# A change to a kernel

A Trainium2 kernel in Tile for eight cores. Each change is traced through the code before it is run; then its result is given, and at the end why.

## The reference

~~~python
import math
import jax, jax.numpy as jnp
from jax import lax
import numpy as np
D_MODEL = 1024
BATCH = 1
SEQ = 512
DEPTH = 2
CHUNK = 64
EPS = 1e-6
ROPE_THETA = 10000.0
A_WIDTH = 512
A_GROUPS = 4
A_GROUP_DIM = A_WIDTH // A_GROUPS
A_BLOCK = 128
B_HEADS = 4
B_HEAD_DIM = 128
B_WIDTH = B_HEADS * B_HEAD_DIM
IDX_HEADS = 8
IDX_DIM = 64
TOPK_MAX = 256
Q_BLOCK = 128
SPLIT_SIZES = (A_WIDTH, A_WIDTH, A_WIDTH,
               B_WIDTH, B_WIDTH, B_WIDTH, B_WIDTH,
               IDX_HEADS * IDX_DIM, IDX_DIM, IDX_HEADS,
               D_MODEL, D_MODEL)
IN_WIDTH = sum(SPLIT_SIZES)
kernel_name = "hybrid_gmlp_dsa_gated_trunk"
def rms_norm(x, g):
    x32 = x.astype(jnp.float32)
    y = x32 * lax.rsqrt(jnp.mean(x32 * x32, axis=-1, keepdims=True) + EPS)
    return (y * g.astype(jnp.float32)).astype(x.dtype)
def layer_norm(x, g, b):
    x32 = x.astype(jnp.float32)
    mu = jnp.mean(x32, axis=-1, keepdims=True)
    xc = x32 - mu
    y = xc * lax.rsqrt(jnp.mean(xc * xc, axis=-1, keepdims=True) + EPS)
    return (y * g.astype(jnp.float32) + b.astype(jnp.float32)).astype(x.dtype)
def rope_tables(s, dim, dtype):
    pos = jnp.arange(s, dtype=jnp.float32)
    inv = ROPE_THETA ** (-jnp.arange(0, dim, 2, dtype=jnp.float32) / dim)
    ang = pos[:, None] * inv[None, :]
    return jnp.cos(ang).astype(dtype), jnp.sin(ang).astype(dtype)
def apply_rope(x, cos, sin):
    x1, x2 = jnp.split(x, 2, axis=-1)
    c = cos[:, None, :]
    s = sin[:, None, :]
    return jnp.concatenate([x1 * c - x2 * s, x1 * s + x2 * c], axis=-1)
def split_columns(proj):
    points = []
    acc = 0
    for size in SPLIT_SIZES[:-1]:
        acc += size
        points.append(acc)
    return jnp.split(proj, points, axis=-1)
def spatial_gating_branch(u, v, z, ws, bs, ln_g, ln_b):
    b, s, _ = u.shape
    v = layer_norm(v, ln_g, ln_b)
    chunk_id = jnp.arange(A_BLOCK) // CHUNK
    mask = chunk_id[None, :] <= chunk_id[:, None]
    w = jnp.where(mask[None], ws, jnp.zeros_like(ws))
    vb = v.reshape(b, s // A_BLOCK, A_BLOCK, A_GROUPS, A_GROUP_DIM)
    mixed = jnp.einsum('gij,bnjgc->bnigc', w, vb) + bs.T[:, :, None]
    return u * mixed.reshape(b, s, A_WIDTH) * jax.nn.silu(z)
def sparse_attention_branch(q, k, v, qi, ki, wi, topk):
    b, s, h, dh = q.shape
    nb = s // Q_BLOCK
    key_chunk = jnp.arange(s) // CHUNK
    ki32 = ki.astype(jnp.float32)
    gather = jax.vmap(lambda arr, ix: arr[ix])
    att_scale = B_HEAD_DIM ** -0.5
    idx_scale = (IDX_DIM ** -0.5) * (IDX_HEADS ** -0.5)
    def block(args):
        n, qb, qib, wib = args
        q_chunk = (n * Q_BLOCK + jnp.arange(Q_BLOCK)) // CHUNK
        admissible = key_chunk[None, :] <= q_chunk[:, None]
        logits = jnp.einsum('bqhd,bsd->bqhs', qib.astype(jnp.float32), ki32)
        score = jnp.einsum('bqh,bqhs->bqs', wib.astype(jnp.float32), jax.nn.relu(logits)) * idx_scale
        score = jnp.where(admissible[None], score, -jnp.inf)
        _, idx = lax.top_k(score, topk)
        valid = key_chunk[idx] <= q_chunk[None, :, None]
        kg = gather(k, idx)
        vg = gather(v, idx)
        att = jnp.einsum('bqhd,bqkhd->bqhk', qb, kg).astype(jnp.float32) * att_scale
        att = jnp.where(valid[:, :, None, :], att, -jnp.inf)
        p = jax.nn.softmax(att, axis=-1).astype(v.dtype)
        return jnp.einsum('bqhk,bqkhd->bqhd', p, vg)
    to_blocks = lambda t: jnp.moveaxis(t.reshape((b, nb, Q_BLOCK) + t.shape[2:]), 1, 0)
    out = lax.map(block, (jnp.arange(nb), to_blocks(q), to_blocks(qi), to_blocks(wi)))
    return jnp.moveaxis(out, 0, 1).reshape(b, s, h * dh)
def setup_float32(seed: int = 0) -> dict:
    key = jax.random.key(0)
    ks = jax.random.split(key, 16)
    f32 = jnp.float32
    nrm = lambda k, shape, scale: jax.random.normal(k, shape, f32) * scale
    return {
        "x": jax.random.normal(ks[0], (BATCH, SEQ, D_MODEL), f32),
        "norm_g": 1.0 + nrm(ks[1], (DEPTH, D_MODEL), 0.02),
        "w_in": nrm(ks[2], (DEPTH, D_MODEL, IN_WIDTH), D_MODEL ** -0.5),
        "gate_b": nrm(ks[3], (DEPTH, 2, D_MODEL), 0.02),
        "a_ln_g": 1.0 + nrm(ks[4], (DEPTH, A_WIDTH), 0.02),
        "a_ln_b": nrm(ks[5], (DEPTH, A_WIDTH), 0.02),
        "a_ws": nrm(ks[6], (DEPTH, A_GROUPS, A_BLOCK, A_BLOCK), A_BLOCK ** -0.5),
        "a_bs": 1.0 + nrm(ks[7], (DEPTH, A_GROUPS, A_BLOCK), 0.02),
        "q_norm_g": 1.0 + nrm(ks[8], (DEPTH, B_HEAD_DIM), 0.02),
        "k_norm_g": 1.0 + nrm(ks[9], (DEPTH, B_HEAD_DIM), 0.02),
        "w_oa": nrm(ks[10], (DEPTH, A_WIDTH, D_MODEL), A_WIDTH ** -0.5),
        "w_ob": nrm(ks[11], (DEPTH, B_WIDTH, D_MODEL), B_WIDTH ** -0.5),
        "w_out": nrm(ks[12], (DEPTH, D_MODEL, D_MODEL), D_MODEL ** -0.5),
    }
def reference_float32(x, norm_g, w_in, gate_b, a_ln_g, a_ln_b, a_ws, a_bs, q_norm_g, k_norm_g,
              w_oa, w_ob, w_out):
    b, s, _ = x.shape
    topk = min(TOPK_MAX, s // 4)
    cos_q, sin_q = rope_tables(s, B_HEAD_DIM, x.dtype)
    cos_i, sin_i = rope_tables(s, IDX_DIM, x.dtype)
    for l in range(DEPTH):
        h = rms_norm(x, norm_g[l])
        proj = jnp.einsum('bsd,de->bse', h, w_in[l])
        (a_u, a_v, a_z, b_q, b_k, b_v, b_z, i_q, i_k, i_w, g_a, g_b) = split_columns(proj)
        y_a = spatial_gating_branch(jax.nn.gelu(a_u), jax.nn.gelu(a_v), a_z,
                                    a_ws[l], a_bs[l], a_ln_g[l], a_ln_b[l])
        q = apply_rope(rms_norm(b_q.reshape(b, s, B_HEADS, B_HEAD_DIM), q_norm_g[l]), cos_q, sin_q)
        k = apply_rope(rms_norm(b_k.reshape(b, s, B_HEADS, B_HEAD_DIM), k_norm_g[l]), cos_q, sin_q)
        v = b_v.reshape(b, s, B_HEADS, B_HEAD_DIM)
        qi = apply_rope(i_q.reshape(b, s, IDX_HEADS, IDX_DIM), cos_i, sin_i)
        ki = apply_rope(i_k[:, :, None, :], cos_i, sin_i)[:, :, 0, :]
        att = sparse_attention_branch(q, k, v, qi, ki, i_w, topk)
        y_b = att * jax.nn.silu(b_z)
        o_a = jnp.einsum('bse,ed->bsd', y_a, w_oa[l])
        o_b = jnp.einsum('bse,ed->bsd', y_b, w_ob[l])
        merged = jax.nn.sigmoid(g_a + gate_b[l, 0]) * o_a + jax.nn.sigmoid(g_b + gate_b[l, 1]) * o_b
        x = x + jnp.einsum('bsd,de->bse', merged, w_out[l])
    return x
_drawn_inputs = setup_float32
def setup_float32(seed=0):
    import zlib
    import numpy as np
    out = dict(_drawn_inputs(seed))
    spreads = {}
    factors = {'norm_g': 3.473,
     'gate_b': 8.0,
     'a_ln_g': 8.0,
     'a_ln_b': 8.0,
     'a_bs': 8.0,
     'q_norm_g': 8.0,
     'k_norm_g': 8.0}
    for name, (base, spread) in spreads.items():
        noise = np.random.default_rng([zlib.crc32(name.encode()), seed]).standard_normal(out[name].shape)
        drawn = base * np.exp(spread * noise) if base else spread * noise
        out[name] = __import__('jax').numpy.asarray(drawn.astype(out[name].dtype))
    for name, factor in factors.items():
        out[name] = (out[name] * factor).astype(out[name].dtype)
    return out
def setup_inputs():
    return {k: jnp.asarray(v).astype(jnp.bfloat16) for k, v in setup_float32(0).items()}
def reference(**inputs):
    out = reference_float32(**{k: v.astype(jnp.float32) for k, v in inputs.items()})
    return jax.tree.map(lambda v: v.astype(jnp.bfloat16), out)
~~~

## The kernel

This version passes the check below. Parts that the changes do not touch are left out, as marked.

~~~python
import numpy as np
import ml_dtypes
import concourse.bass as bass
from concourse import mybir
AF = mybir.ActivationFunctionType
ALU = mybir.AluOpType
AX = mybir.AxisListType
BF = mybir.dt.bfloat16
F16 = mybir.dt.float16
F32 = mybir.dt.float32
EPS = 1e-6
NEG = -1.0e30
# ... lines 13 to 19 left out
def _tables():
# ... lines 21 to 33 left out
    for c in range(8):
        rows = slice(64 * c, 64 * c + 64)
        core[c, :, 0:64] = ci[rows, :][:, f].T
        core[c, :, 64:128] = si[rows, :][:, f].T * sgn[:, None]
# ... lines 38 to 55 left out
class InOrder:
    def __init__(self, tc, eng):
        self.tc, self.eng, self.last = tc, eng, None
    def chain(self, ins):
        if self.last is not None:
# ... lines 61 to 69 left out
def after(tc, later, earlier, kind=mybir.DependencyClass.Sync):
    reason = mybir.DependencyReason.DATA if kind == mybir.DependencyClass.Sync else mybir.DependencyReason.SCHED_ONLY
    tc.add_manual_dep(later, earlier.name, mybir.DependencyInfo(kind, reason))
def kernel(tc, ins, outs):
# ... lines 74 to 83 left out
    V, A, G, T, S = (InOrder(tc, e) for e in (nc.vector, nc.scalar, nc.gpsimd, nc.tensor, nc.sync))
    with tc.sbuf_pool(name="sb", bufs=1) as sb, tc.sbuf_pool(name="wk", bufs=1) as wk, tc.psum_pool(name="ps", bufs=8) as ps:
        def bank(shape, dt=F32, tag="t"):
            return ps.tile(shape, dt, name="bk_" + tag, tag=tag, bufs={"c": 4, "t": 3, "s": 1}[tag])
        def st(shape, dt, name):
            return sb.tile(shape, dt, name=name)
        def bc(ap, shape):
            return ap.to_broadcast(shape)
        G_ = [None]
        def load(t, src):
            i = S.dma_start(out=t, in_=src)
            if G_[0] is not None:
# ... lines 96 to 104 left out
        c16 = st([128, 256], F16, "c16")
# ... lines 106 to 108 left out
        def weights(l):
# ... lines 110 to 115 left out
            def cols(key, col, n, name=None, o=0, tot=None, ks=slice(0, 8)):
                t = tile(key, [128, 8, tot or n], name)
                load(t[:, ks, o:o + n], w[128 * ks.start:128 * ks.stop, col].rearrange(rows, p=128))
            for h in range(2):
                yield lambda h=h: cols("idx", slice(C_IQ, C_IQ + 584), 584, ks=slice(4 * h, 4 * h + 4))
# ... lines 121 to 134 left out
                load(t[:, 0, :], ins["q_norm_g"][l].partition_broadcast(128))
                load(t[:, 1, :], ins["k_norm_g"][l].partition_broadcast(128))
                if l == 0:
                    load(rq[:], rq_t[:, :].rearrange("p (a n d) -> p a n d", a=2, n=4))
            yield small
            yield lambda: cols("uz", bass.ds(pid * 128 + (pid // 4) * 512, 128), 128)
            yield lambda: cols("g", bass.ds(pid * 256 + C_GA, 256), 256)
            yield lambda: cols("bz", bass.ds(pid * 64 + C_BZ, 64), 64)
            def small2():
                t = tile("ws", [64, 4, 128])
                load(t[:], ins["a_ws"][l, :, bass.ds((pid % 2) * 64, 64), :].rearrange("g i j -> i g j"))
                t = tile("row", [1, 768])
                load(t[:, 0:512], ins["a_ln_b"][l:l + 1, :])
                load(t[:, 512:768].rearrange("o (g i) -> o g i", g=4), ins["a_bs"][l:l + 1, :, bass.ds((pid % 2) * 64, 64)])
            yield small2
            def ow(key, a, b, n):
                t = tile(key, [128, n, 1024], f"{key}{l}")
                load(t[:, a:b, :], ins[key][l, 128 * a:128 * b, :].rearrange(rows, p=128))
            for h in range(2):
                yield lambda h=h: ow("w_oa", 2 * h, 2 * h + 2, 4)
            yield lambda: ow("w_out", 0, 2, 8)
            for h in range(2):
                yield lambda h=h: ow("w_ob", 2 * h, 2 * h + 2, 4)
            for h in range(1, 4):
                yield lambda h=h: ow("w_out", 2 * h, 2 * h + 2, 8)
        todo = [*weights(0), *weights(1)]
        def pump(n, gate):
            G_[0] = gate.ins if isinstance(gate, bass.BassInstruction) else gate
            for _ in range(n):
                if todo:
                    todo.pop(0)()
        pump(5, None)
        eyeb, selb, onesb = cbf[:, 0:128], cbf[:, 128:384], cbf[:, 384:512]
        eye16, perm16 = c16[:, 0:128], c16[:, 128:256]
        ones32 = st([64, 128], F32, "ones32")
        V.memset(ones32[:], 1.0)
        mhalf = st([128, 4], F32, "mhalf")
        V.memset(mhalf[:], -0.5)
        warm = st([128, 512], BF, "warm")
        V.memset(warm[:], 1.0)
        def heat(dst, n):
            for _ in range(n):
                T.matmul(dst, lhsT=warm[:, 0:128], rhs=warm[:], start=True, stop=True, skip_group_check=True)
        hb = bank([128, 512], tag="s")
        heat(hb[:], 5)
        xT = st([128, 8, 64], F32, "xT")
        pb = bank([128, 8, 64], BF, tag="c")
        for k in range(8):
            T.transpose(pb[:, k, :], xn[:, k * 128:k * 128 + 128], eyeb[0:64, 0:64])
        for hf in range(2):
            V.tensor_copy(xT[:, 4 * hf:4 * hf + 4, :], pb[:, 4 * hf:4 * hf + 4, :])
        pv = bank([128, 28], BF)
        vecT = st([128, 24], F32, "vecT")
        T.transpose(pv[:, 0:16], vec[0:16, :], eyeb[0:16, 0:16])
        V.tensor_copy(vecT[:, 0:16], pv[:, 0:16])
        gbh = st([128, 4], F32, "gbh")
        yA = st([128, 8, 512], BF, "yA")
        for l in range(2):
            d = W[l]
            def wt(shape, dt, name):
                return wk.tile(shape, dt, name=name)
            kiT = wt([128, 8, 64], F16, "kiT")
            hA = wt([128, 8, 512], F16, "hA")
            vA = wt([128, 8, 512], F16, "vA")
            qA = wt([128, 8, 512], F16, "qA")
            gA = wt([128, 8, 256], F16, "gA")
            shared = [kiT[:], hA[:], vA[:], qA[:], gA[:]] + ([yA[:]] if l else [])
            with tc.collective(replica_groups=GROUPS, shared_outs=shared, sems=len(shared)) as cc:
                def send(i, dst, src, pat):
                    n0 = len(nc.cur_bb.bb.instructions)
                    inc = cc.remote_dma_broadcast_einops(dst[:], src, remote_sem=cc.sems[i], **pat)
                    trig = [t for t in nc.cur_bb.bb.instructions[n0:] if "Trigger" in type(t).__name__][-1]
                    G.chain(trig)
                    cc.wait_inc(cc.sems[i], inc, acquire=[dst[:]])
                    return trig
                GATHER = dict(repeat="R p f -> S p R f")
                sq = wt([128, 8, 64], BF, "sq")
                for hf in range(2):
                    A.activation(out=sq[:, 4 * hf:4 * hf + 4, :], in_=xT[:, 4 * hf:4 * hf + 4, :], func=AF.Square)
                xg = wt([128, 8, 64], F32, "xg")
# ... lines 215 to 225 stand in the diff
                G.tensor_tensor(out=rstd[:], in0=ms[:], in1=mhalf[0:64, 0:1], op=ALU.pow)
                dg = wt([64, 64], F32, "dg")
# ... lines 228 to 260 stand in the diff
                for dst, src, o in ((t1, pi, 0), (t2, pir, 64)):
                    V.tensor_tensor(out=dst[:, 0:4, :], in0=src[:, 0:256].rearrange("p (b i) -> p b i", b=4), in1=bc(core[:, o:o + 64].unsqueeze(1), [128, 4, 64]), op=ALU.mult)
                V.tensor_tensor(out=qk16[:, 0:4, :], in0=t1[:, 0:4, :], in1=t2[:, 0:4, :], op=ALU.add)
                hA4 = hA[:].rearrange("p r (k i) -> p r k i", k=8)
                iw = wt([128, 8], F32, "iw")
                A.copy(iw[:], pi[:, 256:264])
                wd = wt([128, 8, 128], F16, "wd")
                for h in range(8):
                    if h % 2:
                        V.tensor_scalar(out=wd[:, h, :], in0=eye16, scalar1=iw[:, h:h + 1], scalar2=None, op0=ALU.mult)
                    else:
                        A.activation(out=wd[:, h, :], in_=eye16, func=AF.Copy, scale=iw[:, h:h + 1])
                if l == 0:
# ... lines 274 to 280 stand in the diff
                    for r in rs:
# ... lines 282 to 291 stand in the diff
                    s = hs[0] % 2
                    for j, h in enumerate(hs):
                        for kh in range(2):
                            T.matmul(psc[64 * kh:64 * kh + 64, j, :], lhsT=qk16[64 * s:64 * s + 64, h // 2, :],
                                     rhs=kiT[64 * s:64 * s + 64, 4 * kh:4 * kh + 4, :], start=True, stop=True)
                    if bi % 2 == 0:
                        irl = A.activation(out=rl[:, 2 * bi:2 * bi + 2, :], in_=psc[:], func=AF.Relu)
                    else:
                        irl = V.tensor_scalar(out=rl[:, 2 * bi:2 * bi + 2, :], in0=psc[:], scalar1=0.0, scalar2=None, op0=ALU.max)
                for bi in range(4):
                    for j in range(2):
                        T.matmul(pS[:], lhsT=wd[:, order[bi][j], :], rhs=rl[:, 2 * bi + j, :], start=False, stop=(bi == 3 and j == 1))
                if l == 0:
                    pump(3, irl)
                m8 = wt([128, 128], F32, "m8")
                sw = wt([128, 128], F32, "sw")
                cur = wt([128, 256], F32, "cur")
                def rounds():
                    for r in range(16):
                        src = pS if r == 0 else cur
                        im = V.max(out=m8[:, 8 * r:8 * r + 8], in_=src[:])
                        if r < 15:
                            V.match_replace(out=cur[:], in_to_replace=m8[:, 8 * r:8 * r + 8], in_values=src[:], imm_value=GONE)
                        if r == 14:
                            for o in range(2):
                                A.copy(sw[64 * o:64 * o + 64, 0:120], m8[64 - 64 * o:128 - 64 * o, 0:120])
                        yield im
                top = rounds()
                def topk(n):
                    for _ in range(n):
                        im = next(top)
                    return im
                junk1 = wt([128, 1], F32, "junk1")
                A.activation(out=junk1[:], in_=mhalf[:, 0:1], func=AF.Gelu_apprx_tanh)
                gs = wt([128, 128], F32, "gs")
                gt = wt([128, 128], F32, "gt")
                G.tensor_scalar(out=gt[:], in0=d["qkg"][:, 0, :], scalar1=core[:, 129:130], scalar2=None, op0=ALU.mult)
                G.tensor_scalar(out=gs[:], in0=d["qkg"][:, 1, :], scalar1=core[:, 130:131], scalar2=None, op0=ALU.mult)
                G.tensor_tensor(out=gs[:], in0=gs[:], in1=gt[:], op=ALU.add)
                G.tensor_scalar(out=gt[:, 0:64], in0=gs[:, 64:128], scalar1=-1.0, scalar2=None, op0=ALU.mult)
                rg = wt([128, 2, 4, 2, 64], F32, "rg")
# ... lines 333 to 364 stand in the diff
                            T.matmul(pg[:], lhsT=lt, rhs=hA4[:, :, k, :], start=(k == 0), stop=(k == 7))
                    else:
                        for k in range(8):
                            for hf in range(2):
                                T.matmul(pg[64 * hf:64 * hf + 64], lhsT=d["bz"][:, k, :], rhs=hA4[:, :, k, :], start=(k == 0), stop=(k == 7))
                    if a < 2:
                        A.activation(out=gu[:, :, a, :], in_=pg[:], func=AF.Tanh, bias=gbh[:, 2 * l + a:2 * l + a + 1], scale=0.5)
                    else:
                        A.copy(gu[:, :, a, :], pg[:])
                pw = bank([128, 4, 64], BF)
                for g in range(4):
                    T.transpose(pw[:, g, :], d["ws"][:, g, :], eyeb[0:64, 0:64])
                wT = wt([128, 4, 64], BF, "wT")
                A.activation(out=wT[:], in_=pw[:], func=AF.Copy, scale=core[:, 128:129])
                gate(2)
                psr = bank([1, 256])
                T.matmul(psr[:], lhsT=onesb[:, 0:1], rhs=wT[:].rearrange("p g i -> p (g i)"), start=True, stop=True)
                srow = wt([1, 256], F16, "srow")
                A.copy(srow[:], psr[:])
                gate(0)
                pB = bank([128, 4, 64])
                for g in range(4):
                    T.matmul(pB[:, g, :], lhsT=d["row"][:, 128 * g:128 * g + 128], rhs=srow[:, 64 * g:64 * g + 64], start=True, stop=False)
# ... lines 388 to 408 stand in the diff
                topk(1)
                mv = wt([128, 2], F32, "mv")
                V.bn_aggr(out=mv[:], in_=bst[:])
                vr = wt([128, 2], F32, "vr")
                G.tensor_scalar(out=vr[:, 0:1], in0=mv[:, 1:2], scalar1=EPS, scalar2=None, op0=ALU.add)
                G.tensor_tensor(out=vr[:, 1:2], in0=vr[:, 0:1], in1=mhalf[:, 0:1], op=ALU.pow)
                topk(2)
                vn = wt([128, 4, 128], F16, "vn")
                V.tensor_scalar(out=vn[:], in0=vg[:], scalar1=mv[:, 0:1], scalar2=vr[:, 1:2], op0=ALU.subtract, op1=ALU.mult)
                qo = wt([128, 4, 64], F16, "qo")
                A.copy(qo[:], qA[:, 0:4, bass.ds(pida * 64, 64)])
                px = bank([128, 512], tag="c")
                px3 = px[:].rearrange("p (b i) -> p b i", b=8)
                L = [bank([128, 512], tag="c") for _ in range(2)]
                for hp in range(2):
                    for j in range(2):
                        T.matmul(L[hp][64 * j:64 * j + 64, :], lhsT=qo[:, 2 * hp + j, :], rhs=qA[:, 4 + 2 * hp + j, :], start=True, stop=False, skip_group_check=True)
                pm = bank([128, 4, 64])
                for g in range(4):
                    T.matmul(pm[:, g, :], lhsT=vn[:, g, :], rhs=wT[:, g, :], start=True, stop=True)
                ug = wt([128, 4, 64], F32, "ug")
                A.activation(out=ug[:], in_=gv[:, 0:4, 2, :], func=AF.Gelu_apprx_tanh)
# ... lines 431 to 439 stand in the diff
                    A.activation(out=zs[o], in_=gv[o, hf::2, 3, :], func=AF.Tanh, scale=0.5)
                for hf in range(2):
                    o = slice(64 * hf, 64 * hf + 64)
# ... lines 443 to 453 stand in the diff
                V.scalar_tensor_tensor(out=mm[:], in0=m8[:], scalar=NEGT, in1=sw[:, ::-1], op0=ALU.max, op1=ALU.max)
                thr = wt([128, 1], F32, "thr")
# ... lines 456 to 462 stand in the diff
                nb = wt([128, 2], F32, "nb")
                zz = wt([128, 2], F32, "zz")
                rz = wt([128, 2], F32, "rz")
                ya = wt([128, 4, 64], F16, "ya")
                poa = bank([128, 8, 64])
                m1 = wt([128, 8, 64], F16, "m1")
                xh = wt([128, 8, 64], F16, "xh")
                def outp(m, last, kk):
                    if l == 0:
                        for b in range(8):
                            for k in kk:
                                T.matmul(px3[:, b, :], lhsT=d["w_out"][:, k, 128 * b:128 * b + 128], rhs=m[:, k, :], start=(not last and b == 0 and k == 0), stop=(last and k == 7), skip_group_check=True)
                        return
                    for k in kk:
                        for hf in range(2):
                            o = slice(64 * hf, 64 * hf + 64)
                            T.matmul(px[o, :], lhsT=m[:, k, :], rhs=d["w_out"][:, k, 512 * hf:512 * hf + 512], start=(not last and k == 0), stop=(last and k == 7), skip_group_check=True)
                    if not last and kk[-1] == 7:
                        for hf in range(2):
# ... lines 482 to 500 stand in the diff
                    o = slice(4 * hf, 4 * hf + 4)
                    return V.scalar_tensor_tensor(out=dst[:, o, :].rearrange("p (r j) i -> p r j i", j=2), in0=gv[:, 4 * a + 2 * hf:4 * a + 2 * hf + 2, 0:2, :], scalar=1.0,
                                                  in1=p[:, o, :].rearrange("p (r j) i -> p r j i", j=2), op0=ALU.add, op1=ALU.mult)
                rzb = [bank([128, 128]) for _ in range(2)]
                dz = wt([128, 2, 128], F16, "dz")
                PT = wt([128, 2, 4, 128], F16, "PT")
                po = bank([128, 4, 64], tag="c")
                for hp in range(2):
                    V.reciprocal(out=rz[:, hp:hp + 1], in_=zz[:, hp:hp + 1])
                    V.tensor_scalar(out=dz[:, hp, :], in0=eyeb, scalar1=rz[:, hp:hp + 1], scalar2=None, op0=ALU.mult)
                    pt = bank([128, 4, 128], F16)
# ... lines 512 to 524 stand in the diff
                        for n in range(4):
                            T.matmul(po[:, h, :], lhsT=vA4[:, 4 + h, n, :], rhs=PT[:, hp, n, 64 * j:64 * j + 64], start=(n == 0), stop=(n == 3))
                outp(m1, False, range(4, 8))
                yb = wt([128, 4, 64], F16, "yb")
                iyb = V.scalar_tensor_tensor(out=yb[:], in0=po[:], scalar=1.0 / 32, in1=zs[:], op0=ALU.mult, op1=ALU.mult)
                pump(4, imb)
                pob = bank([128, 8, 64], tag="c")
                for b in range(8):
                    for k in range(4):
                        T.matmul(pob[:, b, :], lhsT=d["w_ob"][:, k, 128 * b:128 * b + 128], rhs=yb[:, k, :], start=(k == 0), stop=(k == 3))
                m2 = wt([128, 8, 64], F16, "m2")
                for hf in range(2):
                    im2 = gated(m2, pob, 1, hf)
                    outp(m2, True, range(4 * hf, 4 * hf + 4))
                pump(3, iyb)
                if l == 0:
                    pump(3, im2)
                    x1 = st([128, 8, 64], F32, "x1T")
                    for hf in range(2):
                        o = slice(4 * hf, 4 * hf + 4)
                        V.scalar_tensor_tensor(out=x1[:, o, :], in0=px3[:, o, :], scalar=8.0, in1=xT[:, o, :], op0=ALU.mult, op1=ALU.add)
                    xT = x1
                else:
                    yo = wt([128, 512], BF, "yo")
                    V.tensor_scalar(out=yo[:], in0=px[:], scalar1=8.0, scalar2=None, op0=ALU.mult)
                    send(5, yA, yo[:], GATHER)
        for hf in range(2):
            S.dma_start(out=out[0, :, 512 * hf:512 * hf + 512].rearrange("(r i) c -> i r c", r=8), in_=yA[64 * hf:64 * hf + 64, :, :])
~~~

## The check

Each version is built for the chip and then run in the instruction-level simulator with its race detector on. The run must end, and the outputs must be finite and agree with the reference within bounds. A version can fail by a data race, a semaphore race, a deadlock, NaN or inf, wrong values, a read of memory that it has not written, or a refusal by the build. The simulator fills memory that was never written with NaN and refuses most reads of bytes that still belong to an earlier tile. Tile gives a tile its slot at its first write; tiles of one tag take their slots in the order in which the code first writes them, while other ready work may be reordered; a deadlock over slots is found when the kernel is built.

## Change 1, to the kernel above

~~~diff
--- before.py
+++ after.py
@@ -215,11 +215,11 @@
                 V.tensor_tensor(out=xg[:], in0=xT[:], in1=bc(vecT[:, 8 * l:8 * l + 8].unsqueeze(2), [128, 8, 64]), op=ALU.mult)
                 if l:
                     hb = bank([128, 512], tag="s")
-                heat(hb[:], 4)
+                heat(hb[:], 3 if l else 4)
                 pss = bank([64, 1], tag="c")
                 for k in range(8):
                     T.matmul(pss[:], lhsT=sq[:, k, :], rhs=onesb[:, 0:1], start=(k == 0), stop=(k == 7))
-                heat(hb[:], 3)
+                heat(hb[:], 2)
                 ms = wt([64, 1], F32, "ms")
                 V.tensor_scalar(out=ms[:], in0=pss[:], scalar1=1.0 / 1024, scalar2=EPS, op0=ALU.mult, op1=ALU.add)
                 rstd = wt([64, 1], F32, "rstd")
@@ -228,33 +228,36 @@
                 V.tensor_scalar(out=dg[:], in0=eyeb[0:64, 0:64], scalar1=rstd[:], scalar2=None, op0=ALU.mult)
                 prs = bank([128, 64], tag="c")
                 T.matmul(prs[:], lhsT=ones32[:], rhs=dg[:], start=True, stop=True)
-                heat(hb[:], 3)
+                heat(hb[:], 2)
                 hT = wt([128, 8, 64], F16, "hT")
-                ih = V.tensor_tensor(out=hT[:], in0=xg[:], in1=bc(prs[:].unsqueeze(1), [128, 8, 64]), op=ALU.mult)
-                send(1, hA, hT[:].rearrange("p k i -> p (k i)"), GATHER)
+                for hf in range(2):
+                    o = slice(4 * hf, 4 * hf + 4)
+                    V.tensor_tensor(out=hT[:, o, :], in0=xg[:, o, :], in1=bc(prs[:].unsqueeze(1), [128, 4, 64]), op=ALU.mult)
                 wi = d["idx"]
                 pk = bank([128, 64], tag="c")
                 pi = bank([128, 264], tag="c")
                 for s in range(2):
                     for k in range(8):
                         T.matmul(pk[64 * s:64 * s + 64, :], lhsT=wi[:, k, 512:576], rhs=hT[:, k, :], start=(k == 0), stop=(k == 7))
-                for b in range(4):
-                    for k in range(8):
-                        T.matmul(pi[:, 64 * b:64 * b + 64], lhsT=wi[:, k, 128 * b:128 * b + 128], rhs=hT[:, k, :], start=(k == 0), stop=(k == 7))
-                for s in range(2):
-                    for k in range(8):
-                        T.matmul(pi[64 * s:64 * s + 64, 256:264], lhsT=hT[:, k, :], rhs=wi[:, k, 576:584], start=(k == 0), stop=(k == 7))
                 xi = wt([128, 320], F16, "xi")
                 t1 = wt([128, 5, 64], F32, "t1")
                 t2 = wt([128, 5, 64], F32, "t2")
                 qk16 = wt([128, 5, 64], F16, "qk16")
+                pkr = bank([128, 64], tag="c")
                 A.copy(xi[:, 256:320], pk[:])
-                pkr = bank([128, 64], tag="c")
-                T.matmul(pkr[:], lhsT=perm16, rhs=xi[:, 256:320], start=True, stop=True)
                 V.tensor_tensor(out=t1[:, 4, :], in0=pk[:], in1=core[:, 0:64], op=ALU.mult)
+                for b in range(4):
+                    for k in range(8):
+                        T.matmul(pi[:, 64 * b:64 * b + 64], lhsT=wi[:, k, 128 * b:128 * b + 128], rhs=hT[:, k, :], start=(k == 0), stop=(k == 7))
+                    if b == 0:
+                        T.matmul(pkr[:], lhsT=perm16, rhs=xi[:, 256:320], start=True, stop=True)
                 V.tensor_tensor(out=t2[:, 4, :], in0=pkr[:], in1=core[:, 64:128], op=ALU.mult)
                 iki = V.tensor_tensor(out=qk16[:, 4, :], in0=t1[:, 4, :], in1=t2[:, 4, :], op=ALU.add)
                 send(0, kiT, qk16[:, 4, :], GATHER)
+                ih = send(1, hA, hT[:].rearrange("p k i -> p (k i)"), GATHER)
+                for s in range(2):
+                    for k in range(8):
+                        T.matmul(pi[64 * s:64 * s + 64, 256:264], lhsT=hT[:, k, :], rhs=wi[:, k, 576:584], start=(k == 0), stop=(k == 7))
                 A.copy(xi[:, 0:256], pi[:, 0:256])
                 pir = bank([128, 256], tag="c")
                 T.matmul(pir[:], lhsT=perm16, rhs=xi[:, 0:256], start=True, stop=True)
@@ -274,7 +277,7 @@
                     T.transpose(pv[:, 16:28], gbr[:], eyeb[0:12, 0:12])
                     V.tensor_copy(vecT[:, 16:24], pv[:, 16:24])
                     V.tensor_scalar(out=gbh[:], in0=pv[:, 24:28], scalar1=0.5, scalar2=None, op0=ALU.mult)
-                    pump(5, iki)
+                    pump(5, ih)
                 pq = bank([128, 4, 128])
                 pvv = bank([128, 4, 128])
                 def vqproj(dst, o, rs):
@@ -282,10 +285,11 @@
                         p0 = 64 * (r % 2)
                         for k in range(8):
                             T.matmul(dst[p0:p0 + 64, r // 2, :], lhsT=hA4[:, r, k, :], rhs=d["vq"][:, k, o:o + 128], start=(k == 0), stop=(k == 7))
-                vqproj(pq, 128, range(3))
                 order = [(0, 2), (1, 3), (4, 6), (5, 7)]
                 rl = wt([128, 8, 256], F16, "rl")
-                pS = bank([128, 256], tag="s")
+                pS2 = bank([128, 512], tag="s")
+                pS = pS2[:, 0:256]
+                heat(pS2[:], 4)
                 T.matmul(pS[:], lhsT=eyeb, rhs=adm[:], start=True, stop=False)
                 for bi, hs in enumerate(order):
                     psc = bank([128, 2, 256], tag="c")
@@ -333,32 +337,31 @@
                 G.tensor_tensor(out=rg[:, 0], in0=bc(rq[:, 0].unsqueeze(2), [128, 4, 2, 64]), in1=bc(gs[:].rearrange("p (t d) -> p t d", t=2).unsqueeze(1), [128, 4, 2, 64]), op=ALU.mult)
                 for t, src in enumerate((gt, gs)):
                     G.tensor_tensor(out=rg[:, 1, :, t, :], in0=rq[:, 1], in1=bc(src[:, 0:64].unsqueeze(1), [128, 4, 64]), op=ALU.mult)
-                vqproj(pq, 128, range(3, 8))
+                vqproj(pq, 128, range(8))
                 vqproj(pvv, 0, range(8))
+                xq = wt([128, 4, 2, 64], F32, "xq")
+                A.copy(xq[:].rearrange("p n t d -> p n (t d)"), pq[:])
                 ss4 = wt([128, 4], F32, "ss4")
                 junk = wt([128, 128], F32, "junk")
                 for n in range(4):
                     A.activation(out=junk[:], in_=pq[:, n, :], func=AF.Square, accum_out=ss4[:, n:n + 1])
+                u1 = wt([128, 4, 2, 64], F16, "u1")
+                u2 = wt([128, 4, 2, 64], F16, "u2")
+                rs4 = wt([128, 4], F32, "rs4")
+                G.tensor_tensor(out=u1[:], in0=xq[:], in1=rg[:, 0], op=ALU.mult)
                 G.tensor_scalar(out=ss4[:], in0=ss4[:], scalar1=1.0 / 128, scalar2=EPS, op0=ALU.mult, op1=ALU.add)
-                rs4 = wt([128, 4], F32, "rs4")
                 G.tensor_tensor(out=rs4[:], in0=ss4[:], in1=mhalf[:], op=ALU.pow)
                 vme = wt([128, 4, 128], F16, "vme")
                 A.copy(vme[:], pvv[:])
                 iv = send(2, vA, vme[:].rearrange("p n c -> p (n c)"), GATHER)
-                pump(2, iv)
-                xq = wt([128, 4, 2, 64], F32, "xq")
-                for n in range(4):
-                    A.activation(out=xq[:, n, :, :].rearrange("p t d -> p (t d)"), in_=pq[:, n, :], func=AF.Copy, scale=rs4[:, n:n + 1])
-                u1 = wt([128, 4, 2, 64], F32, "u1")
-                u2 = wt([128, 4, 2, 64], F32, "u2")
-                G.tensor_tensor(out=u1[:], in0=xq[:], in1=rg[:, 0], op=ALU.mult)
                 for t in range(2):
                     G.tensor_tensor(out=u2[:, :, t, :], in0=xq[:, :, 1 - t, :], in1=rg[:, 1, :, t, :], op=ALU.mult)
-                qn = wt([128, 4, 128], F16, "qn")
-                G.tensor_tensor(out=qn[:], in0=u1[:].rearrange("p n t d -> p n (t d)"), in1=u2[:].rearrange("p n t d -> p n (t d)"), op=ALU.add)
+                dq = wt([128, 4, 128], F16, "dq")
+                for n in range(4):
+                    A.activation(out=dq[:, n, :], in_=eye16, func=AF.Copy, scale=rs4[:, n:n + 1])
                 gu = wt([128, 8, 4, 64], F16, "gu")
                 def gate(a):
-                    pg = bank([128, 8, 64])
+                    pg = bank([128, 8, 64], tag="c")
                     if a < 3:
                         for k in range(8):
                             lt = d["g"][:, k, 128 * a:128 * a + 128] if a < 2 else d["uz"][:, k, :]
@@ -388,21 +391,22 @@
                     T.matmul(pB[:, g, :], lhsT=onesb[0:1, :], rhs=d["row"][:, 512 + 64 * g:576 + 64 * g], start=False, stop=True)
                 Bt = wt([128, 4, 64], F32, "Bt")
                 A.copy(Bt[:], pB[:])
-                gate(1)
-                ptq = bank([128, 512], F16)
+                ptq = bank([128, 4, 128])
                 for n in range(4):
-                    T.transpose(ptq[:, 128 * n:128 * n + 128], qn[:, n, :], eye16)
+                    for u in (u1, u2):
+                        T.matmul(ptq[:, n, :], lhsT=u[:, n].rearrange("p t d -> p (t d)"), rhs=dq[:, n, :], start=(u is u1), stop=(u is u2))
                 qT = wt([128, 512], F16, "qT")
-                A.copy(qT[:], ptq[:])
-                send(3, qA, qT[:], GATHER)
+                A.copy(qT[:], ptq[:].rearrange("p n d -> p (n d)"))
+                iq = send(3, qA, qT[:], GATHER)
+                pump(1, iq)
                 vA4 = vA[:].rearrange("p r (n c) -> p r n c", n=4)
+                gv = gA[:].rearrange("p r (a i) -> p r a i", a=4)
                 vg = wt([128, 4, 128], F32, "vg")
                 A.activation(out=vg[:], in_=vA4[:, 0:4, bass.ds(pida // 2, 1), :].rearrange("p r o c -> p r (o c)"), func=AF.Gelu_apprx_tanh)
+                gate(1)
                 gate(3)
                 ig = send(4, gA, gu[:].rearrange("p s a i -> p s (a i)"), dict(rearrange="R p S f -> S p R f"))
-                pump(3, ig)
-                vA4 = vA[:].rearrange("p r (n c) -> p r n c", n=4)
-                gv = gA[:].rearrange("p r (a i) -> p r a i", a=4)
+                pump(4, ig)
                 topk(11)
                 bst = wt([128, 6], F32, "bst")
                 V.bn_stats(out=bst[:], in_=vg[:].rearrange("p g c -> p (g c)"))
@@ -431,9 +435,6 @@
                 zt = wt([128, 4, 64], F32, "zt")
                 A.activation(out=zt[:], in_=gv[:, 4:8, 2, :], func=AF.Tanh, scale=0.5)
                 usz = wt([128, 4, 64], F32, "usz")
-                G.tensor_tensor(out=usz[:], in0=zt[:], in1=gv[:, 4:8, 2, :], op=ALU.mult)
-                G.tensor_tensor(out=usz[:], in0=usz[:], in1=gv[:, 4:8, 2, :], op=ALU.add)
-                G.tensor_tensor(out=usz[:], in0=usz[:], in1=ug[:], op=ALU.mult)
                 zs = wt([128, 4, 64], F32, "zs")
                 for hf in range(2):
                     o = slice(64 * hf, 64 * hf + 64)
@@ -443,11 +444,13 @@
                     G.tensor_tensor(out=zt[o], in0=zs[o], in1=gv[o, hf::2, 3, :], op=ALU.mult)
                     G.tensor_tensor(out=zs[o], in0=zt[o], in1=gv[o, hf::2, 3, :], op=ALU.add)
                 topk(1)
+                V.scalar_tensor_tensor(out=usz[:], in0=zt[:], scalar=1.0, in1=gv[:, 4:8, 2, :], op0=ALU.add, op1=ALU.mult)
                 mix = wt([128, 4, 64], F32, "mix")
                 for g in range(4):
                     V.scalar_tensor_tensor(out=mix[:, g, :], in0=pm[:, g, :], scalar=vecT[:, 16 + 4 * l + g:17 + 4 * l + g], in1=Bt[:, g, :], op0=ALU.mult, op1=ALU.add)
                     if g == 1:
                         im = topk(1)
+                V.tensor_tensor(out=usz[:], in0=usz[:], in1=ug[:], op=ALU.mult)
                 for o in range(2):
                     V.tensor_copy(sw[64 * o:64 * o + 64, 120:128], m8[64 - 64 * o:128 - 64 * o, 120:128])
                 mm = wt([128, 128], F32, "mm")
@@ -456,7 +459,7 @@
                 V.tensor_reduce(out=thr[:], in_=mm[:], axis=AX.X, op=ALU.min)
                 mb = wt([128, 256], BF, "mb")
                 imb = V.tensor_scalar(out=mb[:], in0=pS[:], scalar1=thr[:], scalar2=NEG, op0=ALU.is_lt, op1=ALU.mult)
-                pump(4, imb)
+                pump(1, imb)
                 sc = 128 ** -0.5
                 P = wt([128, 2, 512], F16, "P")
                 mx = wt([128, 2], F32, "mx")
@@ -482,19 +485,18 @@
                             o = slice(64 * hf, 64 * hf + 64)
                             for k in range(4):
                                 T.matmul(px[o, 128 * k:128 * k + 128], lhsT=xh[:, 4 * hf + k, :], rhs=eye16, start=False, stop=False, skip_group_check=True)
-                heat(px[:], 12)
+                heat(px[:], 6)
                 for hp in range(2):
                     for kh in range(2):
                         T.matmul(L[hp][:, 256 * kh:256 * kh + 256], lhsT=selb[:, 128 * kh:128 * kh + 128], rhs=mb[:], start=False, stop=(kh == 1), skip_group_check=True)
+                V.scalar_tensor_tensor(out=ya[:], in0=mix[:], scalar=1.0 / 32, in1=usz[:], op0=ALU.mult, op1=ALU.mult)
+                for b in range(8):
+                    for k in range(4):
+                        T.matmul(poa[:, b, :], lhsT=d["w_oa"][:, k, 128 * b:128 * b + 128], rhs=ya[:, k, :], start=(k == 0), stop=(k == 3))
                 for hp in range(2):
                     V.reduce_max(out=mx[:, hp:hp + 1], in_=L[hp][:], axis=AX.X)
                     V.tensor_scalar(out=nb[:, hp:hp + 1], in0=mx[:, hp:hp + 1], scalar1=-sc, scalar2=None, op0=ALU.mult)
                     A.activation(out=P[:, hp, :], in_=L[hp][:], func=AF.Exp, scale=sc, bias=nb[:, hp:hp + 1], accum_out=zz[:, hp:hp + 1])
-                    if hp == 0:
-                        V.scalar_tensor_tensor(out=ya[:], in0=mix[:], scalar=1.0 / 32, in1=usz[:], op0=ALU.mult, op1=ALU.mult)
-                        for b in range(8):
-                            for k in range(4):
-                                T.matmul(poa[:, b, :], lhsT=d["w_oa"][:, k, 128 * b:128 * b + 128], rhs=ya[:, k, :], start=(k == 0), stop=(k == 3))
                 if l:
                     A.activation(out=xh[:], in_=xT[:], func=AF.Copy, scale=1.0 / 8)
                 def gated(dst, p, a, hf):
@@ -512,13 +514,11 @@
                     for n in range(4):
                         T.transpose(pt[:, n, :], P[:, hp, 128 * n:128 * n + 128], eye16)
                     T.matmul(rzb[hp][:], lhsT=onesb, rhs=dz[:, hp, :], start=True, stop=True)
+                    A.copy(PT[:, hp], pt[:])
                     if hp == 0:
-                        V.tensor_copy(PT[:, hp], pt[:])
                         for a in range(2):
                             gated(m1, poa, 0, a)
                         outp(m1, False, range(4))
-                    else:
-                        A.copy(PT[:, hp], pt[:])
                     V.tensor_tensor(out=zs[:, 2 * hp:2 * hp + 2, :], in0=zs[:, 2 * hp:2 * hp + 2, :], in1=rzb[hp][:].rearrange("p (h i) -> p h i", h=2), op=ALU.mult)
                     for j in range(2):
                         h = 2 * hp + j
~~~

### Trace

1. Hunks in order.
   - Head: heat counts on `hb` (tag s) drop; hT is written in halves; `send(1, hA…)` moves after `send(0…)`; `pkr` (tag c) is written inside the `pi` loop; columns 256:264 of `pi` come later.
   - `pump(5, ih)` replaces `iki`.
   - `vqproj(pq, 128, range(3))` leaves the index stage; `pS` becomes the left half of a 512-column bank `pS2` (tag s), heated first.
   - Query path: `xq` is copied unscaled, `u1`/`u2` become F16, `dq` replaces `qn`, and gate banks move from tag t to tag c.
   - `ptq` becomes F32 and is built by matmuls; `gate(1)` moves; pumps become 1 and 4.
   - Three G lines on `usz` go; two V lines on `usz` arrive later.
   - `pump(1, imb)`; heat 6; `ya` and `poa` move ahead of the softmax; the PT copy goes to A for both hp.

2. Head. `hT[:, o, :]` for o = 0:4 and 4:8 covers all 8 blocks, with prs broadcast to [128, 4, 64], so every byte the pk matmuls read is written. Slots of tag c (4) go in first-write order pss, prs, pk, pi, then pkr. `pkr = bank(...)` stands before its matmul, but the slot comes at that matmul, after the b = 0 group of pi. It takes the pss slot, which `V.tensor_scalar(out=ms[:], in0=pss[:]…` frees earlier. The matmul needs `A.copy(xi[:, 256:320], pk[:])`, which depends only on pk. No cycle arises. The interleaved pkr matmul is in another bank, so pi's `has_written` bits stay.

3. `send(0…)` and then `send(1…)` chain on G, with sems 0 and 1 kept apart. hA is first read by vqproj and the gates, after the send. `ih` is now a trigger; `pump` accepts either kind, and `pump(2, iv)` already passed one. This closes.

4. `pS2`: does heating spoil the score sum? heat writes 512 columns with start=True. Then `T.matmul(pS[:], lhsT=eyeb, rhs=adm[:], start=True…` clears the bank's bits and overwrites columns 0:256, as the Trainium skill's PSUM page states for a first matmul. The other columns are never read. The earlier `hb` has no reader and its last heat precedes; in layer 1 `hb` needs layer 0's pS, last read by `imb`. No deadlock there.

5. Gates on tag c: after pir and four psc come pg(2), pg(0), pg(1), pg(3), px, L0, L1, po, pob. Each psc is released by its relu and each pg by its activation. px, L0 and L1 hold three banks, po takes the fourth, and pob takes an L bank after Exp. Tag t runs pv, pq, pvv, pw, psr, pB, ptq, pm, poa, pt0, rzb0, pt1, rzb1 over 3 slots. psr needs pq released, which `A.copy(xq…)` and the four squares do before `wT` in A's order. ptq needs pw released, which `wT` does. poa needs pB released, which `A.copy(Bt[:], pB[:])` does. All of these precede their takers.

6. Query arithmetic. `u1` and `u2` are unnormalised. For n = 0, u1 starts and u2 stops: ptq[:, 0, :] = (u1+u2).T @ diag(rs4[:, 0]), the scaled transpose. For n = 3 it is the same at columns 384:512. Each group closes before the next start, so clearing bits of the bank does no harm. ptq is 4×128×4 = 2048 bytes, one bank. G reads xq from SBUF and never pq. `dq` reads rs4 after the G pow. This path gives the old values up to rounding.

7. Pumps before the layer 0 output products: 5+5+3+1+4+1 = 19 loads. The printed loads of one layer number 15, plus those in the left-out lines 121 to 134, which cannot be counted here. In layer 1 the iq and ig pumps add five before `w_oa` is used. Layer 0 totals 29 against 32 before. With 16 or 17 loads per layer, all are traced before use.

8. `usz`: does zt still hold the tanh of branch A's z where it is now read? The writer is `A.activation(out=zt[:], in_=gv[:, 4:8, 2, :], func=AF.Tanh, scale=0.5)`. The removed G lines read zt right there. Next, A fills zs[o] with tanh of `gv[o, hf::2, 3, :]/2`. Then the second loop runs:
   - hf = 0: o = 0:64, `G.tensor_tensor(out=zt[o], in0=zs[o], in1=gv[o, hf::2, 3, :], op=ALU.mult)` overwrites zt[0:64].
   - hf = 1: o = 64:128 overwrites zt[64:128].

   After both trips all 128 partitions and all 4×64 columns of zt hold b_z·tanh(b_z/2). The hunks and the printed lines 440 to 442 adjoin, so nothing unseen restores zt.

9. Following that on: `V.scalar_tensor_tensor(out=usz[:], in0=zt[:], scalar=1.0, in1=gv[:, 4:8, 2, :], op0=ALU.add, op1=ALU.mult)` stands after the loop and after `topk(1)`. Tile orders the read after the G writes by trace order, so this is no race: V sees the overwritten zt on every schedule. The result is (1 + b_z·tanh(b_z/2))·a_z, where 2·silu(a_z) = (1 + tanh(a_z/2))·a_z is needed. With b_z = 2 and a_z = −2, that is (1 + 1.52)·(−2) ≈ −5.05 against (1 − 0.76)·(−2) ≈ −0.48.

10. The wrong usz is multiplied by ug, then `ya` = mix·usz/32 feeds poa, gated m1 and the residual, in both layers. The a_ln_g and a_bs gains are 8 times larger, so mix is not small and the error is of the size of the branch itself. Values stay finite: tanh is bounded and b_z is moderate, so ya in F16 after the 1/32 does not plausibly overflow. The branch B use of zs is intact, since zs[o] = zt[o] + gv.

11. The rest. `ya` before the reductions on V needs mix and usz, both earlier on V. poa's matmuls stand on PE after the mask matmuls, with no read of P, so no cycle. `A.copy(PT[:, hp], pt[:])` reads PSUM F16 into SBUF F16, which ScalarE may do. xq keeps its size, u1 and u2 halve, and dq matches qn, so SBUF does not grow.

12. Weighing: build, slots, semaphores and race order all close on the printed lines. The one certain fault is the reuse of `zt` as scratch by G before its moved reader. It occurs on every schedule and yields finite, clearly wrong outputs, so the forecast is a mismatch with the reference.

Verdict before the run: it gives wrong values (chance of passing: 3 in 100).

### Result

The version gave wrong values.

~~~text
AssertionError: relative error 2.707789e+00 > 2e-2
assert 2.7077886672653855 < 0.02
~~~

## Trying a fix

Steps 8 and 9 found it: the relative error 2.707789e+00 against 2e-2 comes from `zt`, overwritten as scratch before the moved reader. Branch B's product needs storage of its own, so that `usz` stays on V where the change put it.

~~~diff
--- before.py
+++ after.py
@@ -437,4 +437,5 @@
                 usz = wt([128, 4, 64], F32, "usz")
                 zs = wt([128, 4, 64], F32, "zs")
+                zb = wt([128, 4, 64], F32, "zb")
                 for hf in range(2):
                     o = slice(64 * hf, 64 * hf + 64)
@@ -442,6 +443,6 @@
                 for hf in range(2):
                     o = slice(64 * hf, 64 * hf + 64)
-                    G.tensor_tensor(out=zt[o], in0=zs[o], in1=gv[o, hf::2, 3, :], op=ALU.mult)
-                    G.tensor_tensor(out=zs[o], in0=zt[o], in1=gv[o, hf::2, 3, :], op=ALU.add)
+                    G.tensor_tensor(out=zb[o], in0=zs[o], in1=gv[o, hf::2, 3, :], op=ALU.mult)
+                    G.tensor_tensor(out=zs[o], in0=zb[o], in1=gv[o, hf::2, 3, :], op=ALU.add)
                 topk(1)
                 V.scalar_tensor_tensor(out=usz[:], in0=zt[:], scalar=1.0, in1=gv[:, 4:8, 2, :], op0=ALU.add, op1=ALU.mult)
~~~

With `zb` as scratch, `zt` still holds tanh(a_z/2) when V forms `usz`, and `zs` gets its old values. The tile adds 1024 bytes per partition, while `u1` and `u2` in F16 give back 2048, so space should hold. The remaining risk is rounding that the first error hid: `dq` rounds `rs4` to F16, which scales whole rows of sharp logits. That is probably within 2e-2. Chance of passing: 89 in 100.

The patched version passed the check.

The run confirms that `zb` cures the fault: `zt` keeps the tanh until V reads it, and `usz` stays on V. It gives up no part of the change and no overlap, for 1024 bytes per partition. It shows that the rounding of `dq` stays within bounds together with all else, not how large it is, and the patched version was not run on a chip. The printed lines show no second place to mend.

## Why change 1 failed

The code itself decides this: a reader may move later only as far as the next write to the bytes that it reads. Tile keeps conflicting accesses in program order, so it protects the value that the program holds at that point, not the one that the author meant. Before the change the overwrite was harmless, because the first of the three removed G lines read the tanh before the loop, and the other two read only `usz`, `gv` and `ug`.

A chip would give wrong values too: the accesses are correctly ordered and the program itself computes another function.

The trace in hindsight. The forecast was right, and by the real cause; steps 8 and 9 decided it. Recounted: the example values −5.05 and −0.48 hold, as do 19 loads, 15 printed loads, 29 against 32, and 2048 bytes for `ptq`. Two details are false, and neither bears on the verdict. Step 5 lists `px` before L0 and L1, but by first write it comes after them: the matmuls into `L[hp]` stand before `heat(px[:], 6)`, which is the first write of `px`. Step 8 says that the removed G lines read `zt`, but only the first of the three does. Step 7's "16 or 17 loads per layer" rested on left-out lines 121 to 134 and was a guess. The patched version passed with every slot and pump of the change as it stood, so the slots and pumps weighed in steps 2, 5 and 7 are borne out by the build and the simulator only. The trace named no second fault, and none showed.

To carry over. When a change moves the reader of a buffer later, list every write to the bytes it reads between the old and the new place; a reuse as scratch there, correctly ordered by Tile, gives wrong values without any race.
